# A change to a kernel

A Trainium2 kernel in raw Bass. Each change is traced through the code before it is run; then its result is given, and at the end why.

## The inputs

From the reference program:

~~~python
D_MODEL = 1024
BATCH = 1
SEQ = 256
DEPTH = 1
D_MIX = D_MODEL
D_A = D_MIX // 2
D_B = D_MIX - D_A
N_HEADS_A = 8
HEAD_DIM_A = D_A // N_HEADS_A
N_GROUPS_B = 8
GROUP_DIM_B = D_B // N_GROUPS_B
CHUNK = 128
CONV_WIDTH = 31
D_IN = 2 * D_A + 2 * D_B
D_FF = -(-8 * D_MODEL // (3 * 256)) * 256
N_MOD = 6
EPS = 1e-6
CHUNK_2 = 64
MIX_WIDTH = D_MODEL
POOL_WIDTH = MIX_WIDTH // 2
POOL_WINDOWS = (2, 4, 8, 16)
POOL_GROUP = POOL_WIDTH // len(POOL_WINDOWS)
ATTN_HEADS = 8
HEAD_DIM = (MIX_WIDTH - POOL_WIDTH) // ATTN_HEADS
ATTN_WIDTH = ATTN_HEADS * HEAD_DIM
IDX_HEADS = 8
IDX_DIM = 64
TOPK_MAX = 256
Q_BLOCK = 128
ROPE_THETA = 10000.0
MEM_TOKENS = 256
MEM_HEADS = 4
MEM_HEAD_DIM = 128
MEM_WIDTH = MEM_HEADS * MEM_HEAD_DIM
N_GROUPS = 4
EXPERTS_PER_GROUP = 8
EXPERT_FF = 256
TOP_K_EXPERTS = 2
OFF_POOL = 0
OFF_Q = OFF_POOL + POOL_WIDTH
OFF_K = OFF_Q + ATTN_WIDTH
OFF_V = OFF_K + ATTN_WIDTH
OFF_QI = OFF_V + ATTN_WIDTH
OFF_KI = OFF_QI + IDX_HEADS * IDX_DIM
def setup_inputs(seed=0):
    out = dict(first_inputs(seed))
    for name, value in second_inputs(seed + 1).items():
        if name != "x":
            out[name + "_2"] = value
    return out
def setup_inputs(seed=0):
    import zlib
    import numpy as np
    out = dict(_drawn_inputs(seed))
    spreads = {}
    factors = {'a_ln_g': 3.538,
     'a_ln_b': 6.143,
     'b_conv_b': 2.86,
     'b_gn_b': 3.435,
     'mix_norm_2': 3.475,
     'pool_scale_2': 3.772,
     'q_norm_2': 8.0,
     'k_norm_2': 8.0,
     'idx_k_norm_2': 3.271,
     'xattn_norm_2': 8.0,
     'mem_norm_2': 8.0,
     'xattn_q_norm_2': 8.0,
     'xattn_k_norm_2': 8.0,
     'ffn_norm_2': 3.016,
     'router_group_b_2': 3.31,
     'router_expert_b_2': 6.293}
    for name, (base, spread) in spreads.items():
        noise = np.random.default_rng([zlib.crc32(name.encode()), seed]).standard_normal(out[name].shape)
        drawn = base * np.exp(spread * noise) if base else spread * noise
        out[name] = __import__('jax').numpy.asarray(drawn.astype(out[name].dtype))
    for name, factor in factors.items():
        out[name] = (out[name] * factor).astype(out[name].dtype)
    return out
~~~

## The kernel

This version passes the check below. Parts that the changes do not touch are left out, as marked.

~~~python
from contextlib import ExitStack
import numpy as np
import concourse.bass as bass
from concourse import mybir
F32 = mybir.dt.float32
F32R = mybir.dt.float32r
ALU = mybir.AluOpType
ACT = mybir.ActivationFunctionType
AX = mybir.AxisListType
P = 128
NT = 2
D = 1024
EPS = 1e-6
TAPS = 31
DFF = 2816
NZ = 2632
SLOTS = 8
UNITS = 3
# ... lines 19 to 22 left out
class Engine:
    def __init__(self, sem):
        self.sem, self.count, self.items = sem, 0, []
    def do(self, fn, *args, after=(), signal=True, **kw):
        if signal:
            self.count += 1
        if len(args) == 1 and isinstance(args[0], ByRound):
            args = args[0].args
        self.items.append((fn, args, kw, flat(after), signal))
        return (self.sem, self.count) if signal else None
    def dma(self, fn, dst, src, sem, after=()):
        self.items.append((fn, (dst, src), {}, flat(after), sem))
    def last(self):
        return (self.sem, self.count)
    def emit_round(self, eng, i, per_round):
        seen = {}
        for fn, args, kw, after, signal in self.items:
            for sem, value in after:
                if seen.get(id(sem), -1) < value:
                    eng.wait_ge(sem, i * per_round[id(sem)] + (value + 1))
                    seen[id(sem)] = value
# ... lines 44 to 46 left out
            if signal is True:
                ins.then_inc(self.sem, 1)
            elif signal:
                ins.then_inc(signal, 16)
    def emit(self, eng):
        seen = {}
        for fn, args, kw, after, signal in self.items:
            for sem, value in after:
                if seen.get(id(sem), 0) < value:
                    eng.wait_ge(sem, value)
                    seen[id(sem)] = value
            ins = fn(*args, **kw)
            if signal is True:
                ins.then_inc(self.sem, 1)
# ... lines 61 to 73 left out
        self.view, self.ready, self.free = view, token, None
def bc(ap, axis, shape):
    return ap.unsqueeze(axis).to_broadcast(shape)
class Unit:
    def __init__(self, chunk, view, last):
        self.chunk, self.view, self.last = chunk, view, last
        self.hi = self.lo = self.ready = None
def build(nc, A, out):
    ctx = ExitStack()
    with ctx:
        def sb(name, shape, dt=F32, where=ctx):
            return where.enter_context(nc.sbuf_tensor(name, shape, dt))
        def sem(name):
            return ctx.enter_context(nc.semaphore(name))
        ring = sb("ring", [P, SLOTS, 2048])
        X = sb("X", [P, NT, D])
        XN = sb("XN", [P, NT, D])
        ident = sb("ident", [P, P])
        ones = sb("ones", [P, P])
        Z = sb("Z", [P, NT, NZ])
        SR = sb("SR", [P, 2, 8, 256])
        QT = sb("QT", [P, 4, 256])
        KT = sb("KT", [P, 4, 256])
        PT = sb("PT", [P, 8, 2, P])
        YT = sb("YT", [P, 8, 256])
        KM = sb("KM", [P, 4, 256])
        VM = sb("VM", [P, NT, 512])
        gcol = sb("gcol", [P, 7, 8])
# ... lines 102 to 105 left out
        ss = sb("ss", [P, NT, 2])
        rs = sb("rs", [P, NT])
        most = sb("most", [P, 1], mybir.dt.int32)
        first = ExitStack()
        AH = sb("AH", [P, 8, 256], F32R, first)
        AL = sb("AL", [P, 8, 256], F32R, first)
# ... lines 112 to 115 left out
        CN = sb("CN", [P, 3, 512], F32, first)
        JK = sb("JK", [P, 512], F32, first)
        KI = XN[:, 1, 0:256]
        cr = sb("cr", [P, 8, 32], F32, first)
        colv = sb("colv", [P, 5, 8], F32, first)
        ccol = sb("ccol", [P, 8], F32, first)
# ... lines 122 to 127 left out
        xqk = sb("xqk", [P, 2], F32, first)
        mst = sb("mst", [P, 16], F32, first)
        ps = [ctx.enter_context(nc.psum_tensor(f"ps{i}", [P, 512], F32)) for i in range(8)]
        pe, v, a, g = (Engine(sem(n)) for n in ("s_pe", "s_dve", "s_act", "s_pool"))
        slots = [ring[:, i, :] for i in range(SLOTS)]
        slot_sem = [sem(f"s_slot{i}") for i in range(16)]
        slot_count = [0] * 16
        slot_last = [None] * 16
        slot_turn = [0]
# ... lines 137 to 144 stand in the diff
            s = slot_turn[0] % len(slots)
            slot_turn[0] += 1
            dmas = [(dst(slots[s]), src) for dst, src in parts]
            slot_count[s] += 16 * len(dmas)
            c = Chunk(slots[s], (slot_sem[s], slot_count[s]))
            stream.append((slot_last[s], dmas, s))
            slot_last[s] = c
            return c
        def kn(k, n):
            return lambda s: s[:, 0:k * n].rearrange("p (k n) -> p k n", k=k)
        def rows8(w, c0, n, k0, nk):
# ... lines 156 to 158 left out
        def half(w, n, kh, rows=rows8):
            return load(rows(w, 512 * n, 512, 4 * kh, 4))
        small = []
        def const(dst, src, s):
            small.append((dst, src, s))
        def vop(fn, *args, after=(), chain=True, **kw):
            own = v.last() if chain and v.count else None
            return v.do(fn, *args, after=[own, after], **kw)
        def aop(fn, *args, after=(), chain=True, **kw):
            own = a.last() if chain and a.count else None
            return a.do(fn, *args, after=[own, after], **kw)
        def gop(fn, *args, after=(), chain=True, **kw):
            own = g.last() if chain and g.count else None
            return g.do(fn, *args, after=[own, after], **kw)
        mm, tr = nc.tensor.matmul, nc.tensor.transpose
# ... lines 174 to 188 stand in the diff
        const(YT[0:8, 4, 0:P], A["a_spatial_b"].rearrange("o h t -> (o h) t"), s_c2)
        const(QT[:, :, :].rearrange("p k n -> p (k n)").rearrange("p (h s) -> p h s", h=8),
              A["a_spatial_w"].rearrange("o h t s -> t (o h) s"), s_c2)
        const(gcol[0:64, 6, :], A["out_norm_a_g"].rearrange("o (p k) -> p (o k)", k=8), s_c2)
        const(gcol[64:128, 6, :], A["out_norm_b_g"].rearrange("o (p k) -> p (o k)", k=8), s_c2)
        C2 = 16 * 7
        for i, n in ((2, "mix_norm_2"), (3, "xattn_norm_2")):
            const(gcol[:, i, :], A[n].rearrange("o (k p) -> p (o k)", p=P), s_c3)
        const(rope[:, 0, :, :], A["cos"].rearrange("(t p) d -> p t d", p=P), s_c3)
        const(rope[:, 1, :, :], A["sin"].rearrange("(t p) d -> p t d", p=P), s_c3)
        for i, n in enumerate(("q_norm_2", "k_norm_2", "idx_k_norm_2")):
            const(hn[:, i, :], A[n].to_broadcast([P, 64]), s_c3)
        const(pscol[:, :], A["pool_scale_2"].rearrange("o (g p) -> p (o g)", p=P), s_c3)
        const(wr[:, :, 0:4], A["router_group_w_2"].rearrange("o (p k) n -> p (o k) n", p=P), s_c3)
        const(wr[:, :, 4:36], A["router_expert_w_2"].rearrange("o (p k) n -> p (o k) n", p=P), s_c3)
# ... lines 204 to 210 stand in the diff
        t_one = gop(nc.gpsimd.memset, ones[:, :], 1.0)
        wsv = QT[:, :, :].rearrange("p k n -> p (k n)").rearrange("p (h s) -> p h s", h=8)
        t_ws = gop(nc.gpsimd.affine_select, out=wsv, in_=wsv, compare_op=ALU.is_ge, fill=0.0, base=0,
                   pattern=[[0, 8], [-1, P]], channel_multiplier=1, after=c2)
        def rstd(dst, src, n, after):
            vop(ts, dst, src, 1.0 / n, EPS, ALU.mult, ALU.add, after=after)
            t = aop(act, dst, dst, ACT.Sqrt, after=v.last(), chain=False)
            return vop(nc.vector.reciprocal, dst, dst, after=t)
        ss_free = [None]
        def squares(t, n, after):
            return aop(act, JK[:, :], X[:, t, 512 * n:512 * n + 512], ACT.Square,
                       accum_out=ss[:, t, n:n + 1], after=[after, ss_free[0]])
# ... lines 223 to 226 left out
        def scaled(ready):
            out_ = []
            for t in range(NT):
                if t:
                    out_.append(aop(act, XN[:, t, :], X[:, t, :], ACT.Copy, scale=rs[:, t:t + 1],
                                    after=[ready], chain=False))
                else:
# ... lines 234 to 240 stand in the diff
                for k in (2 * kk, 2 * kk + 1):
                    for t in range(NT):
                        last = k % 2 == 1 and t == 1
                        tok = pe.do(tr, ps[b][:, (k % 2) * 256 + t * P:(k % 2) * 256 + (t + 1) * P],
                                    src(t)[:, cols(k)], ident[:, :], signal=last,
                                    after=[ready[t] if isinstance(ready, list) else ready, t_id, bank_free[b]])
                jobs.append((kk, b, tok))
            return jobs
        cols128 = lambda k: slice(P * k, P * k + P)
        def turn_out(jobs, dst, scale, shift, after, engine="both"):
            done = {}
            for kk, b, tok in jobs:
                these = []
                for k in (2 * kk, 2 * kk + 1):
                    src = ps[b][:, (k % 2) * 256:(k % 2) * 256 + 256]
                    on_act = engine == "act" or (engine == "both" and kk % 2)
                    w = [tok, after]
                    if on_act:
                        if shift is None:
                            these.append(aop(act, dst[:, k, :], src, ACT.Copy, scale=scale[:, k:k + 1],
                                             after=w, chain=False))
                        else:
                            these.append(aop(act, dst[:, k, :], src, ACT.Identity, scale=scale[:, k:k + 1],
                                             bias=shift[:, k:k + 1], after=w, chain=False))
                    elif shift is None:
                        these.append(vop(ts, dst[:, k, :], src, scale[:, k:k + 1], None, ALU.mult,
                                         after=w, chain=False))
                    else:
                        these.append(vop(ts, dst[:, k, :], src, scale[:, k:k + 1], shift[:, k:k + 1],
                                         ALU.mult, ALU.add, after=w, chain=False))
                bank_free[b] = these
                done[kk] = these
            return done
        op_free = [None]
        def split(src, done, kks=range(4)):
            ready = {}
            for kk in kks:
                ks = slice(2 * kk, 2 * kk + 2)
                t1 = aop(act, AH[:, ks, :], src[:, ks, :], ACT.Copy, after=[done[kk], op_free[0]], chain=False)
                t2 = vop(tt, AL[:, ks, :], src[:, ks, :], AH[:, ks, :].bitcast(F32), ALU.subtract,
                         after=[t1, op_free[0]], chain=False)
                ready[2 * kk] = ready[2 * kk + 1] = [t1, t2]
            return ready
        units = []
        n_split, n_used = [0], [0]
        unit_free = [None] * UNITS
# ... lines 287 to 293 left out
        def ahead(unit, m=UNITS - 1):
            if unit is not None:
                n_used[0] = units.index(unit) + 1
            upto = n_used[0] - 1 + m
            while n_split[0] <= min(upto, len(units) - 1):
                u = units[n_split[0]]
                i = n_split[0] % UNITS
                w = u.view.shape[1]
                u.index = i
                u.hi, u.lo = HI[:, i, 0:w], LO[:, i, 0:w]
                t1 = aop(act, u.hi, u.view, ACT.Copy, after=[u.chunk.ready, unit_free[i]], chain=False)
                u.ready = vop(tt, u.lo, u.view, u.hi.bitcast(F32), ALU.subtract, after=[t1, unit_free[i]],
                              chain=False)
                if u.last:
                    u.chunk.free = u.ready
                n_split[0] += 1
        def exact(dst, lh, ll, rh, rl, start, stop, after, signal=False):
            pe.do(mm, dst, lh, rh, start=start, stop=False, signal=False, after=after)
            pe.do(mm, dst, lh, rl, start=False, stop=False, signal=False)
            return pe.do(mm, dst, ll, rh, start=False, stop=stop, signal=signal)
        def declare(w, ns, rows, nk=8, k0=0):
            out_ = []
            for n in ns:
                us = []
                for kh in range(nk // 4):
                    c = load(rows(w, 512 * n, 512, k0 + 4 * kh, 4))
# ... lines 320 to 326 stand in the diff
                    for t in range(NT):
                        pe.do(mm, ps[bb[t]][:, :], ones[0:1, :], bias.view[0:1, 512 * n:512 * n + 512], start=True,
                              stop=False, signal=False, after=[bias.ready, t_one, bank_free[bb[t]]])
                for i, u in enumerate(us):
                    ahead(u)
                    for t in range(NT):
                        for j in range(2):
# ... lines 334 to 341 left out
                            if t == 0:
                                first_tok = tok
                    unit_free[u.index] = tok
                    if background is not None:
                        next(background, None)
                for t in range(NT):
                    bank_free[bb[t]] = evac(n, t, bb[t], (first_tok, evac_tok)[t])
# ... lines 349 to 440 stand in the diff
                r = 32 * (j0 + h)
                for k in range(8):
                    tok = pe.do(mm, ps[b][64 * h:64 * h + 64, k:k + 1], CN[r:r + 1, q, k:512:8],
                                ones[r:r + 1, 0:1], start=True, stop=True, signal=(k == 7),
                                after=[ready, bank_free[b]])
            t = aop(act, colv[:, dst, :], ps[b][:, 0:8], ACT.Copy, after=[tok, free], chain=False)
            bank_free[b] = t
            return t
        def spread(q, j0, ready, n):
            b = take()
            r = 32 * (j0 + n)
            tok = pe.do(mm, ps[b][:, :], ones[r:r + 1, :], CN[r:r + 1, q, :], start=True, stop=True,
                        after=[ready, bank_free[b]])
# ... lines 454 to 466 stand in the diff
                            ALU.add, after=[t_m1, t_sh1, t_xt], chain=False) for k in (2 * kk, 2 * kk + 1)]
        t_op = split(XT, done)
        BC = XN[:, :, :].rearrange("p t (a n) -> p (t a) n", n=512)
        bcs = []
        for i, n in enumerate(("a_ln_g", "a_ln_b", "b_gn_g", "b_gn_b")):
            bcs.append((BC[:, i, :], A[n].to_broadcast([P, 512]), s_bc))
        t_bc = (s_bc, 64)
        Zf = Z[:, :, :].rearrange("p t n -> p (t n)")
        U = Zf[:, 0:1024].rearrange("p (t n) -> p t n", t=2)
        V = Zf[:, 1024:2048].rearrange("p (t n) -> p t n", t=2)
        Y = Zf[:, 2048:4096].rearrange("p (t n) -> p t n", t=2)
        TM = Zf[:, 4096:5120].rearrange("p (t n) -> p t n", t=2)
        YC = flat2(SR[:, 0, :, :])[:, 0:4 * 286].rearrange("p (c n) -> p c n", c=4)
# ... lines 480 to 483 left out
        for ct in range(4):
            tok = pe.do(tr, ps[b][:, 32 * ct:32 * ct + TAPS], YT[0:TAPS, ct, 0:P], ident[0:TAPS, 0:TAPS],
                        signal=False, after=[c2, t_id, bank_free[b]])
        tok = pe.do(tr, ps[b][:, 128:136], YT[0:8, 4, 0:P], ident[0:8, 0:8])
        t_ytfree = tok
# ... lines 489 to 491 left out
        bank_free[b] = [t_cw, t_bs]
        WT = flat2(KT[:, :, :]).rearrange("p (h s) -> p h s", h=8)
        t_wT = []
        for hh in range(2):
            b = take()
            for h in range(4):
                tok = pe.do(tr, ps[b][:, h * P:(h + 1) * P], wsv[:, 4 * hh + h, :], ident[:, :],
                            signal=(h == 3), after=[t_ws, bank_free[b]])
            t = aop(act, WT[:, 4 * hh:4 * hh + 4, :], ps[b][:, :].rearrange("p (h s) -> p h s", h=4), ACT.Copy,
# ... lines 501 to 530 stand in the diff
                     after=[toks[1, ct], c2], chain=False)
            t2 = vop(stt, YC[:, ct, 30:286], ps[b][:, 0:256], bcol[:, ct:ct + 1], SG[:, ct, :],
# ... lines 533 to 538 stand in the diff
                for ct in range(4):
                    src = YC[:, ct, j:j + 256]
                    if j == 0:
                        prev[ct] = vop(ts, CV[:, ct, :], src, cw[:, ct, 0:1], cw[:, ct, 31:32], ALU.mult, ALU.add,
                                       after=[t_y[ct], t_cw, c2, t_pad], chain=False)
# ... lines 544 to 569 stand in the diff
                ALU.add, after=[tok, t_bs], chain=False)
            bank_free[b] = v.last()
# ... lines 572 to 585 stand in the diff
        tm4 = TM[:, :, :].rearrange("p t (c d) -> p t c d", c=8)
        bbs = []
        for t in range(NT):
            b = take()
            for ct in range(4):
                tok = pe.do(tr, ps[b][:, ct * P:(ct + 1) * P], CV[:, ct, t * P:(t + 1) * P], ident[:, :],
                            signal=(ct == 3), after=[prev, bank_free[b]])
# ... lines 593 to 620 left out
        jobs = turn_in(lambda t: Y[:, t, :], v.last())
        t_op = split(YT, turn_out(jobs, YT, gcol[:, 6, :], None, [c1, c2, t_ytfree]))
# ... lines 623 to 658 left out
        t_xn = scaled([t_r, t_bcfree, g.last()])
# ... lines 660 to 662 left out
        jobs = turn_in(lambda t: XN[:, t, :], t_xn)
        t_op = split(YT, turn_out(jobs, YT, colv[:, 4, :], colv[:, 2, :], [t_m2, t_sh2]))
# ... lines 665 to 680 left out
        for i in range(NPAIR + 1):
            if i < NPAIR:
# ... lines 683 to 690 left out
                bb = [take(range(4)), take(range(4))]
# ... lines 692 to 723 left out
        op_free[0] = tok
# ... lines 725 to 739 left out
        nfg.free = v.last()
# ... lines 741 to 750 left out
        jobs = turn_in(lambda t: X[:, t, :], t_x, cols=cols128)
        t_op = split(YT, turn_out(jobs, YT, gcol[:, 2, :], None, c3))
# ... lines 753 to 760 left out
        CG = RT[:, 0:384].rearrange("p (i t d) -> p i t d", i=3, t=2)
        SN = RT[:, 384:768].rearrange("p (i t d) -> p i t d", i=3, t=2)
# ... lines 763 to 823 left out
        unit_free[u.index] = tok
        bg = chainof(heads(2048, 8, 4, rope[:, 0], rope[:, 1], False),
                     heads(2560, 1, 5, CG[:, 2], SN[:, 2], True), mark("qi", box))
        s_k = declare(w2, [2], rows128)
        project(s_q, t_op, z_out, background=bg)
        for _ in bg:
# ... lines 830 to 834 left out
        bg = chainof(heads(512, 8, 1, CG[:, 0], SN[:, 0], True), mark("q", box))
        s_v = declare(w2, [3], rows128)
        s_u = declare(w2, [0], rows128)
        project(s_k, t_op, z_out, background=bg)
# ... lines 839 to 849 left out
        QI = YT[:, 4:8, :]
        t_qiT = turn_heads(2048, QI, box["qi"])
        b = take()
        for r in range(2):
            for t in range(NT):
                tok = pe.do(tr, ps[b][0:64, 256 * r + P * t:256 * r + P * t + P], Z[:, t, 2560:2624],
                            ident[:, :], signal=(t == 1), after=[box["qi"], bank_free[b]])
        aop(act, KI[0:64, :], ps[b][0:64, 0:256], ACT.Copy, after=tok, chain=False)
# ... lines 858 to 864 stand in the diff
                    h = 4 * quad + 2 * i + par
                    tok = pe.do(mm, ps[bb[par]][:, 256 * i:256 * i + W], lhs[64 * par:64 * par + 64, h // 2, P * t:P * t + P],
                                rhs(par, h, W), start=True, stop=True, after=[ready, bank_free[bb[par]]])
            return bb, tok
        R0 = flat2(SR[:, 1, 0:4, :]).rearrange("p (h n) -> p h n", h=8)
        R1 = PT[:, :, :, :].rearrange("p a b c -> p (a b c)").rearrange("p (h n) -> p h n", h=8)
        t_rel = [None, None]
        for t in range(NT):
            W = P * (t + 1)
            R_ = (R0, R1)[t]
            for quad in range(2):
                bb, tok = pair_scores(t, W, QI, lambda par, h, w: KI[64 * par:64 * par + 64, 0:w], [t_qiT, t_ki], quad)
                for par in range(2):
                    src = ps[bb[par]][:, :].rearrange("p (i n) -> p i n", i=2)[:, :, 0:W]
# ... lines 879 to 881 left out
        def index_scores():
            last = [None, None]
            for h in range(8):
                for t in range(NT):
                    W = P * (t + 1)
# ... lines 887 to 896 left out
            for t in range(NT):
                W = P * (t + 1)
                last[t] = vop(nc.vector.memset, SX[0:64, 0, t, W - 64:W], FILL, after=last[t], chain=False)
            for r in range(8):
                for t in range(NT):
                    W = P * (t + 1)
                    last[t] = vop(nc.vector.max, st[:, 48 + 8 * t:56 + 8 * t], SX[:, 0, t, 0:W], after=last[t],
                                  chain=False)
                for t in range(NT):
                    W = P * (t + 1)
# ... lines 907 to 910 left out
            for t in range(NT):
                W = P * (t + 1)
# ... lines 913 to 915 left out
        bg = chainof(bg, heads(1024, 8, 2, CG[:, 1], SN[:, 1], True), mark("k", box), index_scores())
        project(s_v, t_op, z_out, background=bg)
        project(s_u, t_op, z_out, background=bg)
# ... lines 919 to 921 left out
        s_pool = declare(w_o2, [0, 1], rows128, nk=4)
# ... lines 923 to 925 left out
        bb, tk = [], []
        for gi in range(4):
# ... lines 928 to 935 left out
        pm.free = tok
        for gi in range(4):
# ... lines 938 to 944 left out
        pw.free = tok2
        for _ in range(4):
            next(bg, None)
        t_op = split(YT, pool_done, kks=(0, 1))
        project(s_pool, t_op, added(False), background=bg)
        for _ in bg:
# ... lines 951 to 959 left out
        def softmax_start(t, nh, W, ready):
# ... lines 961 to 963 left out
            for h in range(nh):
                t_e = aop(act, SC_[:, h, 0:W], SC_[:, h, 0:W], ACT.Exp, bias=st[:, o + 8 + h:o + 9 + h],
                          accum_out=st[:, o + 16 + h:o + 17 + h], after=v.last(), chain=False)
            return t_e
        def softmax_end(t, nh, t_e, nk, values, vready, dst, ob, PT_, free):
# ... lines 969 to 972 left out
            for h0 in range(0, nh, per):
# ... lines 974 to 980 left out
                src = ps[b][:, :].rearrange("p (i k n) -> p i k n", i=per, k=nk)
# ... lines 982 to 1029 left out
        t1, t_otr = turn_rows(4, t_o)
        t_op = split(YT, {2: t1, 3: t1}, kks=(2, 3))
        project(s_attn, t_op, added(), k0=4)
# ... lines 1033 to 1036 left out
        jobs = turn_in(lambda t: X[:, t, :], t_x, cols=cols128)
        t_op = split(YT, turn_out(jobs, YT, gcol[:, 3, :], None, c3))
        t_rs = row_scale()
        QS = Z[:, :, 0:512]
# ... lines 1041 to 1051 left out
        t_qk, _ = heads_turned(QS, v.last(), QT, xqk[:, 0:1])
# ... lines 1053 to 1069 left out
        t1, t_otr = turn_rows(0, t_o)
        t_op = split(YT, {0: t1, 1: t1}, kks=(0, 1))
# ... lines 1072 to 1083 left out
        t_xn = scaled([t_r, t_xw, t_otr])
        jobs = turn_in(lambda t: XN[:, t, :], t_xn)
# ... lines 1086 to 1110 left out
        gop(nc.gpsimd.iota, desc, pattern=[[-1, 8]], base=8, channel_multiplier=0,
            allow_small_or_imprecise_dtypes=True, after=[tok, t_xw])
        gop(nc.gpsimd.iota, iot128, pattern=[[1, P]], base=0, channel_multiplier=0,
            allow_small_or_imprecise_dtypes=True)
        gop(nc.gpsimd.memset, tri, 1.0)
        gop(nc.gpsimd.affine_select, out=tri, in_=tri, compare_op=ALU.is_gt, fill=0.0, base=0,
            pattern=[[1, P]], channel_multiplier=-1)
# ... lines 1118 to 1144 left out
        aop(act, w2t, w2t, ACT.Exp, after=v.last())
        vop(ts, w1t, w2t, 1.0, None, ALU.add, after=a.last())
# ... lines 1147 to 1162 left out
        tok = pe.do(mm, ps[b][:, 32:64], ones[:, :], As[:, 0, :], start=False, stop=True)
        pe.do(mm, ps[b][:, 64:96], ones[:, :], As[:, 0, :], start=True, stop=False, signal=False)
        tok = pe.do(mm, ps[b][:, 64:96], ones[:, :], As[:, 1, :], start=False, stop=True)
# ... lines 1166 to 1168 left out
        bank_free[b] = vop(tt, rk, rk, ps[b][:, 0:64].rearrange("p (t e) -> p t e", t=2), ALU.add, after=tok)
# ... lines 1170 to 1286 left out
        W = {}
# ... lines 1288 to 1308 left out
        tok = combine(*pend_c)
# ... lines 1310 to 1315 left out
        lp, lv, la, lg = (Engine(sem(n)) for n in ("r_pe", "r_dve", "r_act", "r_sp"))
        s_w = sem("r_load")
# ... lines 1318 to 1330 left out
        start = [(lp.sem, 0), (lv.sem, 0), (la.sem, 0)]
# ... lines 1332 to 1376 left out
        per_round = {id(lp.sem): lp.count, id(lv.sem): lv.count, id(la.sem): la.count, id(s_w): 48}
        s_out = sem("s_out")
        s_go = sem("s_go")
# ... lines 1380 to 1385 left out
        def _(sp):
            for before, dmas, s in stream:
                for sm, val in flat(before.free) if before else []:
                    sp.wait_ge(sm, val)
                for dst, src in dmas:
                    sp.dma_start(dst, src).then_inc(slot_sem[s], 16)
# ... lines 1392 to 1395 left out
            with sp.If(many > CAP):
                sp.sem_inc(s_go, 1)
                with sp.Fori(0, NEXP) as i:
                    sp.wait_ge(lp.sem, i * lp.count + 1)
                    e = i
                    sp.dma_start(kn(8, 256)(wg_), W_g[bass.ds(e, 1)].rearrange("o (p k) f -> p (o k) f", p=P)).then_inc(s_w, 16)
                    sp.dma_start(kn(8, 256)(wu_), W_u[bass.ds(e, 1)].rearrange("o (p k) f -> p (o k) f", p=P)).then_inc(s_w, 16)
                    sp.dma_start(kn(2, D)(wd_), W_d[bass.ds(e, 1)].rearrange("o (p j) d -> p (o j) d", p=P)).then_inc(s_w, 16)
                sp.wait_ge(lv.sem, NEXP * lv.count + 1)
# ... lines 1405 to 1407 left out
        def _(pool):
            g.emit(pool)
            with pool.If(more(pool) > CAP):
                pool.wait_ge(s_go, 1)
                for sm in (lp.sem, lv.sem, la.sem, s_w):
                    pool.sem_inc(sm, 1)
        @block.scalar
        def _(eng):
            for dst, src, s in small:
                eng.dma_start(dst, src, allow_slow_non_contiguous=True).then_inc(s, 16)
# ... lines 1418 to 1451 left out
def kernel(**inputs):
# ... lines 1453 to 1459 left out
    for name in _INS + sorted(tables):
        arr = _np.ascontiguousarray(inputs[name] if name in inputs else tables[name])
        arrays[f"in_{name}_dram"] = arr
        args[name] = nc.dram_tensor(f"in_{name}_dram", arr.shape, _mybir.dt.from_np(arr.dtype),
# ... lines 1464 to 1472 left out
~~~

## The check

Each version is built for the chip and then run in the instruction-level simulator with its race detector on. The run must end, and the outputs must be finite and agree with the reference within bounds. A version can fail by a data race, a semaphore race, a deadlock, NaN or inf, wrong values, a read of memory that it has not written, or a refusal by the build. The simulator fills memory that was never written with NaN and refuses most reads of bytes that still belong to an earlier tile. The race detector takes semaphore waits and drains, with what follows from them, as order. Queue order serves between TensorE's matmuls and transposes, except in the row-tile case below; on another engine it does not order a compute instruction's write after an earlier compute instruction's read, whatever the distance. It also counts as data races, when nothing orders them, two engines on one PSUM bank and 32-partition quadrant, reads included; two matmuls from different row tiles of one tiling mode into one bank and quadrant; and two Pool instructions in which different Q7 cores both read or both write the same 16 partitions, the cores being counted from each operand's start partition. A wait on an engine's compute instruction covers its earlier compute instructions. Most reads of SBUF or PSUM bytes last written under another tensor's name are refused, padding included.

## Change 1, to the kernel above

~~~diff
--- before.py
+++ after.py
@@ -137,8 +137,9 @@
         stream = []
         bank_free = [None] * 8
         turn = [0]
-        def take(banks=range(8)):
-            banks = list(banks)
+        pool_banks = [list(range(8))]
+        def take(banks=None):
+            banks = list(banks or pool_banks[0])
             turn[0] += 1
             return banks[turn[0] % len(banks)]
         def load(*parts):
@@ -174,15 +175,16 @@
         act = nc.scalar.activation
         tt, ts, stt = nc.vector.tensor_tensor, nc.vector.tensor_scalar, nc.vector.scalar_tensor_tensor
         red, copy = nc.vector.tensor_reduce, nc.vector.tensor_copy
+        s_c0, s_cb, s_cb2 = sem("s_c0"), sem("s_cb"), sem("s_cb2")
         s_c1, s_c2, s_c3, s_bc = sem("s_c1"), sem("s_c2"), sem("s_c3"), sem("s_bc")
         p8 = lambda w: w.rearrange("(p k) -> p k", p=P)
+        const(ccol[:, :], A["c"].rearrange("o (p k) -> p (o k)", p=P), s_c0)
         const(X[:, :, :], A["x"].rearrange("o (t p) d -> p (o t) d", p=P), s_c1)
-        const(ccol[:, :], A["c"].rearrange("o (p k) -> p (o k)", p=P), s_c1)
         for i, n in ((4, "mem_norm_2"), (0, "norm1_g"), (1, "norm2_g"), (5, "ffn_norm_2")):
             const(gcol[:, i, :], p8(A[n].rearrange("o d -> (o d)")), s_c1)
         const(xqk[:, 0:1], A["xattn_q_norm_2"].rearrange("o p -> p o"), s_c1)
         const(xqk[:, 1:2], A["xattn_k_norm_2"].rearrange("o p -> p o"), s_c1)
-        C1 = 16 * 8
+        C1 = 16 * 7
         const(bcol[:, :], A["b_in"][0, 1024:2048].rearrange("(k p) -> p k", p=P), s_c2)
         const(YT[0:TAPS, 0:4, 0:P], A["b_conv_w"].rearrange("o j (c p) -> (o j) c p", p=P), s_c2)
         const(cw[:, :, 31], A["b_conv_b"].rearrange("o (c p) -> p (o c)", p=P), s_c2)
@@ -204,7 +206,12 @@
         const(rb[:, 0:4], A["router_group_b_2"].to_broadcast([P, 4]), s_c3)
         const(rb[:, 4:36], A["router_expert_b_2"].to_broadcast([P, 32]), s_c3)
         C3 = 16 * 12
-        c1, c2, c3 = (s_c1, C1), (s_c2, C2), (s_c3, C3)
+        c0, c1, c2, c3 = (s_c0, 16), (s_c1, C1), (s_c2, C2), (s_c3, C3)
+        t_cn = gop(nc.gpsimd.memset, CN[:, :, :], 0.0)
+        for q in range(3):
+            g.dma(nc.gpsimd.dma_start, CN[0:P:32, q, :],
+                  A["ada_b"][0, 2048 * q:2048 * q + 2048].rearrange("(j n) -> j n", j=4), s_cb, after=t_cn)
+        t_cb = (s_cb, 48)
         gop(nc.gpsimd.memset, ident[:, :], 0.0)
         t_id = gop(nc.gpsimd.affine_select, out=ident[:, :], in_=ident[:, :], compare_op=ALU.not_equal,
                    fill=1.0, base=0, pattern=[[-1, P]], channel_multiplier=1)
@@ -234,7 +241,7 @@
                     out_.append(vop(ts, XN[:, t, :], X[:, t, :], rs[:, t:t + 1], None, ALU.mult, after=ready,
                                     chain=False))
             return out_
-        def turn_in(src, ready, cols=lambda k: slice(k, D, 8), kks=range(4), banks=range(8)):
+        def turn_in(src, ready, cols=lambda k: slice(k, D, 8), kks=range(4), banks=None):
             jobs = []
             for kk in kks:
                 b = take(banks)
@@ -320,7 +327,7 @@
                     us += cut(c, 2048)
                 out_.append((n, us))
             return out_
-        def project(strips, ready, evac, bias=None, background=None, k0=0, banks=range(8)):
+        def project(strips, ready, evac, bias=None, background=None, k0=0, banks=None):
             for n, us in strips:
                 bb = [take(banks), take(banks)]
                 if bias is not None:
@@ -349,92 +356,24 @@
             op_free[0] = tok
             return tok
         flat2 = lambda ap: ap.rearrange("p a b -> p (a b)")
-        cm = load((kn(2, D), A["mem_2"].rearrange("o (t p) d -> p (o t) d", p=P)))
-        w_kv = A["xattn_wkv_2"].rearrange("o k n -> (o k) n")
-        kv_strips = declare(w_kv, [0, 1], rows8)
-        MX = cm.view[:, 0:2048].rearrange("p (t d) -> p t d", t=2)
-        HM = PT[:, :, :, :].rearrange("p a b c -> p (a b c)").rearrange("p (k n) -> p k n", k=8)
-        for t in range(NT):
-            for n in range(2):
-                t_x2 = squares(t, n, c1)
-        for t in range(NT):
-            for n in range(2):
-                aop(act, JK[:, :], MX[:, t, 512 * n:512 * n + 512], ACT.Square,
-                    accum_out=mst[:, 2 * t + n:2 * t + n + 1], after=[cm.ready])
-        vop(tt, rs[:, :], ss[:, :, 0], ss[:, :, 1], ALU.add, after=t_x2)
-        ss_free[0] = v.last()
-        rstd(rs[:, :], rs[:, :], D, None)
-        t_xn = scaled(v.last())
-        m4 = mst[:, 0:4].rearrange("p (t n) -> p t n", t=2)
-        vop(tt, mst[:, 4:6], m4[:, :, 0], m4[:, :, 1], ALU.add, after=a.last())
-        rstd(mst[:, 4:6], mst[:, 4:6], D, None)
-        t_mx = [aop(act, MX[:, 0, :], MX[:, 0, :], ACT.Copy, scale=mst[:, 4:5], after=v.last(), chain=False),
-                vop(ts, MX[:, 1, :], MX[:, 1, :], mst[:, 5:6], None, ALU.mult)]
-        jobs = turn_in(lambda t: MX[:, t, :], t_mx)
-        cm.free = jobs[-1][2]
-        t_mT = split(HM, turn_out(jobs, HM, gcol[:, 4, :], None, c1))
-        KS = Z[:, :, 0:512]
-        ahead(None, 3)
-        def kv_out(n, t, b, tok):
-            if n == 0:
-                for h in range(4):
-                    aop(act, JK[:, P * h:P * h + P], ps[b][:, P * h:P * h + P], ACT.Square,
-                        accum_out=mst[:, 8 + 4 * t + h:9 + 4 * t + h], after=[tok], chain=(h == 0))
-                return aop(act, KS[:, t, :], ps[b][:, :], ACT.Copy, after=tok, chain=False)
-            return aop(act, VM[:, t, :], ps[b][:, :], ACT.Copy, after=tok, chain=False)
-        jobs = turn_in(lambda t: XN[:, t, :], t_xn)
-        XT = SR[:, 0, :, :]
-        t_xt = []
-        for kk, b, tok in jobs:
-            t1 = vop(copy, XT[:, 2 * kk:2 * kk + 2, :], ps[b][:, :].rearrange("p (k n) -> p k n", k=2), after=tok,
-                     chain=False)
-            bank_free[b] = t1
-            t_xt.append(t1)
-        t_xnfree = jobs[-1][2]
-        project(kv_strips[0:1], t_mT, kv_out)
-        rstd(mst[:, 8:16], mst[:, 8:16], P, a.last())
-        for t in range(NT):
-            k3 = KS[:, t, :].rearrange("p (h d) -> p h d", h=4)
-            vop(tt, k3, k3, bc(mst[:, 8 + 4 * t:12 + 4 * t], 2, [P, 4, P]), ALU.mult, chain=(t == 0))
-        t_ks = v.last()
-        project(kv_strips[1:2], t_mT, kv_out)
-        t_vm = a.last()
-        def heads_turned(src, ready, dst, scale):
-            for hh in range(2):
-                b = take()
-                for h in (2 * hh, 2 * hh + 1):
-                    for t in range(NT):
-                        tok = pe.do(tr, ps[b][:, (h % 2) * 256 + t * P:(h % 2) * 256 + t * P + P],
-                                    src[:, t, P * h:P * h + P], ident[:, :], signal=(h % 2 == 1 and t == 1),
-                                    after=[ready, bank_free[b]])
-                bank_free[b] = aop(act, dst[:, 2 * hh:2 * hh + 2, :], ps[b][:, :].rearrange("p (h n) -> p h n", h=2),
-                                   ACT.Copy, scale=scale, after=[tok, c3], chain=False)
-            return a.last(), tok
-        t_km, t_kst = heads_turned(KS, t_ks, KM, xqk[:, 1:2])
-        t_sil = aop(act, ccol[:, :], ccol[:, :], ACT.Silu, after=c1)
+        t_sil = aop(act, ccol[:, :], ccol[:, :], ACT.Silu, after=c0)
         t_cr = vop(copy, cr[:, :, :], bc(ccol[:, :], 2, [P, 8, 32]), after=t_sil)
-        def ada_load(w, bias, q):
-            row = load((lambda s: s[0:1, 0:2048], bias[:, 2048 * q:2048 * q + 2048]))
-            return row, [[half(w, 4 * q + j, kh) for j in range(4)] for kh in range(2)]
-        def ada(loaded, dst, dst_free):
-            b = take()
-            row, css = loaded
-            for j in range(4):
-                row.free = pe.do(mm, ps[b][32 * j:32 * j + 32, :], ones[0:1, 0:32], row.view[0:1, 512 * j:512 * j + 512],
-                                 start=True, stop=False, after=[row.ready, t_one, bank_free[b]])
-            for kh in range(2):
-                cs = css[kh]
-                for k in range(4):
-                    for j in range(4):
-                        last = kh == 1 and k == 3
-                        tok = pe.do(mm, ps[b][32 * j:32 * j + 32, :], cr[:, 4 * kh + k, :],
-                                    cs[j].view[:, k * 512:(k + 1) * 512], start=False, stop=last,
-                                    signal=(k == 3), after=[t_cr, cs[j].ready])
-                        if k == 3:
-                            cs[j].free = tok
-            t = aop(act, CN[:, dst, :], ps[b][:, :], ACT.Copy, after=[tok, dst_free], chain=False)
-            bank_free[b] = t
-            return t
+        pool_banks[0] = list(range(7))
+        def ada_half(w, q, kh):
+            return (q, kh, [half(w, 4 * q + j, kh) for j in range(4)])
+        def ada(part, dst=None, bias=None):
+            q, kh, cs = part
+            for k in range(4):
+                for j in range(4):
+                    tok = pe.do(mm, ps[7][32 * j:32 * j + 32, :], cr[:, 4 * kh + k, :],
+                                cs[j].view[:, k * 512:(k + 1) * 512], start=(kh == 0 and k == 0),
+                                stop=(kh == 1 and k == 3), signal=(k == 3), after=[t_cr, cs[j].ready, bank_free[7]])
+                    if k == 3:
+                        cs[j].free = tok
+            if kh == 1:
+                bank_free[7] = vop(tt, CN[:, dst, :], ps[7][:, :], CN[:, dst, :], ALU.add, after=[tok, bias],
+                                   chain=False)
+                return bank_free[7]
         def columns(q, j0, ready, dst, free=None):
             b = take()
             for h in range(2):
@@ -454,13 +393,64 @@
             return b, tok
         def modscale(dst, sc, gi, after):
             return vop(stt, colv[:, dst, :], colv[:, sc, :], 1.0, gcol[:, gi, :], ALU.add, ALU.mult, after=after)
-        t_q0 = ada(ada_load(A["ada_w"], A["ada_b"], 0), 0, None)
+        def heads_turned(src, ready, dst, scale):
+            for hh in range(2):
+                b = take()
+                for h in (2 * hh, 2 * hh + 1):
+                    for t in range(NT):
+                        tok = pe.do(tr, ps[b][:, (h % 2) * 256 + t * P:(h % 2) * 256 + t * P + P],
+                                    src[:, t, P * h:P * h + P], ident[:, :], signal=(h % 2 == 1 and t == 1),
+                                    after=[ready, bank_free[b]])
+                bank_free[b] = aop(act, dst[:, 2 * hh:2 * hh + 2, :], ps[b][:, :].rearrange("p (h n) -> p h n", h=2),
+                                   ACT.Copy, scale=scale, after=[tok, c3], chain=False)
+            return a.last(), tok
+        p1 = ada_half(A["ada_w"], 0, 0)
+        p2 = ada_half(A["ada_w"], 0, 1)
         w_in = A["w_in"].rearrange("o k n -> (o k) n")
+        in_v = declare(w_in, [2], rows8)
+        p3 = ada_half(A["ada_w"], 1, 0)
+        in_g = declare(w_in, [3], rows8)
         brow = load((lambda s: s[0:1, 0:1024], A["b_in"][:, 0:1024]))
-        in_strips = declare(w_in, range(4), rows8)
+        in_u = declare(w_in, [1], rows8)
+        p4 = ada_half(A["ada_w"], 1, 1)
+        cm = load((kn(2, D), A["mem_2"].rearrange("o (t p) d -> p (o t) d", p=P)))
+        in_w = declare(w_in, [0], rows8)
+        p5 = ada_half(A["ada_w"], 2, 0)
+        w_kv = A["xattn_wkv_2"].rearrange("o k n -> (o k) n")
+        kv_k = declare(w_kv, [0], rows8)
+        p6 = ada_half(A["ada_w"], 2, 1)
+        kv_v = declare(w_kv, [1], rows8)
+        p7 = ada_half(A["ada_f_w"], 0, 0)
+        p8_ = ada_half(A["ada_f_w"], 0, 1)
+        out_strips = declare(A["w_out"].rearrange("o k n -> (o k) n"), [0, 1], rows8)
+        for t in range(NT):
+            for n in range(2):
+                t_x2 = squares(t, n, c1)
+        vop(tt, rs[:, :], ss[:, :, 0], ss[:, :, 1], ALU.add, after=t_x2)
+        ss_free[0] = v.last()
+        rstd(rs[:, :], rs[:, :], D, None)
+        t_xn = scaled(v.last())
+        ada(p1)
+        jobs = turn_in(lambda t: XN[:, t, :], t_xn)
+        XT = SR[:, 0, :, :]
+        t_xt = []
+        for kk, b, tok in jobs:
+            t1 = vop(copy, XT[:, 2 * kk:2 * kk + 2, :], ps[b][:, :].rearrange("p (k n) -> p k n", k=2), after=tok,
+                     chain=False)
+            bank_free[b] = t1
+            t_xt.append(t1)
+        t_xnfree = jobs[-1][2]
+        t_q0 = ada(p2, 0, t_cb)
+        def spread(q, j0, ready, n):
+            b = take()
+            r = 32 * (j0 + n)
+            tok = pe.do(mm, ps[b][:, :], ones[r:r + 1, :], CN[r:r + 1, q, :], start=True, stop=True,
+                        after=[ready, bank_free[b]])
+            return b, tok
+        t_sc1 = columns(0, 2, t_q0, 1)
         t_sh1 = columns(0, 0, t_q0, 0)
-        t_sc1 = columns(0, 2, t_q0, 1)
         t_m1 = modscale(4, 1, 0, [t_sc1, c1])
+        ahead(None, 2)
         done = {}
         for kk in range(4):
             done[kk] = [vop(ts, XT[:, k, :], XT[:, k, :], colv[:, 4, k:k + 1], colv[:, 0, k:k + 1], ALU.mult,
@@ -501,30 +491,25 @@
                     after=tok, chain=False)
             bank_free[b] = t
             t_wT.append(t)
-        t_u = {}
-        def in_out(n, t, b, tok):
-            t_u[n, t] = aop(act, (U, V)[n][:, t, :], ps[b][:, :], ACT.Gelu, after=[tok, t_kst], chain=False)
-            return t_u[n, t]
-        project([in_strips[0], in_strips[1]], t_op, in_out, bias=brow)
-        brow.free = op_free[0]
-        for dst, src, s in bcs:
-            a.dma(nc.scalar.dma_start, dst, src, s, after=t_xnfree)
         t_y = []
         bb = [take() for _ in range(4)]
         toks = {}
-        for i, (n, us) in enumerate(in_strips[2:4]):
-            for q, u in enumerate(us):
-                ahead(u)
-                for ct in range(4):
-                    for j in range(2):
-                        k = 2 * q + j
-                        x = slice(512 * j + P * ct, 512 * j + P * ct + P)
-                        tok = exact(ps[bb[ct]][:, 256 * i:256 * i + 256], u.hi[:, x], u.lo[:, x], AH[:, k, :],
-                                    AL[:, k, :], k == 0, k == 7, [t_op[k], u.ready, bank_free[bb[ct]]],
-                                    signal=(j == 1))
-                    toks[i, ct] = tok
-                unit_free[u.index] = tok
-        op_free[0] = tok
+        def by_channel(strips, i):
+            for n, us in strips:
+                for q, u in enumerate(us):
+                    ahead(u)
+                    for ct in range(4):
+                        for j in range(2):
+                            k = 2 * q + j
+                            x = slice(512 * j + P * ct, 512 * j + P * ct + P)
+                            tok = exact(ps[bb[ct]][:, 256 * i:256 * i + 256], u.hi[:, x], u.lo[:, x], AH[:, k, :],
+                                        AL[:, k, :], k == 0, k == 7, [t_op[k], u.ready, bank_free[bb[ct]]],
+                                        signal=(j == 1))
+                        toks[i, ct] = tok
+                    unit_free[u.index] = tok
+        by_channel(in_v, 0)
+        ada(p3)
+        by_channel(in_g, 1)
         for ct in range(4):
             b = bb[ct]
             t1 = aop(act, SG[:, ct, :], ps[b][:, 256:512], ACT.Sigmoid, bias=bcol[:, 4 + ct:5 + ct],
@@ -533,6 +518,8 @@
                      ALU.add, ALU.mult, after=[t1, c2, t_pad], chain=False)
             bank_free[b] = [t1, t2]
             t_y.append(t2)
+        for dst, src, s in bcs:
+            a.dma(nc.scalar.dma_start, dst, src, s, after=t_xnfree)
         prev = [None] * 4
         def taps(lo, hi):
             for j in range(lo, hi):
@@ -544,26 +531,56 @@
                     else:
                         prev[ct] = vop(stt, CV[:, ct, :], src, cw[:, ct, j:j + 1], CV[:, ct, :], ALU.mult, ALU.add,
                                        after=prev[ct], chain=False)
+        def tap_steps(n):
+            for j in range(0, TAPS, n):
+                taps(j, min(j + n, TAPS))
+                yield
+        t_u = {}
+        def in_out(n, t, b, tok):
+            t_u[n, t] = aop(act, (U, V)[n][:, t, :], ps[b][:, :], ACT.Gelu, after=[tok], chain=False)
+            return t_u[n, t]
+        bg = tap_steps(2)
+        project(in_u, t_op, in_out, bias=brow, background=bg)
+        t_q1 = ada(p4, 1, t_cb)
         for t in range(NT):
             vop(nc.vector.bn_stats, st[:, 8 + 6 * t:14 + 6 * t], V[:, t, :], after=t_u[1, t], chain=False)
         for t in range(NT):
             vop(nc.vector.bn_aggr, st[:, 20 + 2 * t:22 + 2 * t], st[:, 8 + 6 * t:14 + 6 * t], chain=(t == 0))
         vop(ts, st[:, 24:26], st[:, 21:24:2], 1.0, EPS, ALU.mult, ALU.add)
         t1 = aop(act, st[:, 24:26], st[:, 24:26], ACT.Sqrt, after=v.last(), chain=False)
-        taps(0, 3)
+        next(bg)
         vop(nc.vector.reciprocal, st[:, 24:26], st[:, 24:26], after=t1)
-        t_mix = []
+        t_v = []
         for t in range(NT):
             vop(ts, V[:, t, :], V[:, t, :], st[:, 20 + 2 * t:21 + 2 * t], st[:, 24 + t:25 + t],
                 ALU.subtract, ALU.mult, chain=(t == 0))
             gop(nc.gpsimd.tensor_tensor, V[:, t, :], V[:, t, :], BC[:, 0, :], ALU.mult, after=[v.last(), t_bc])
-            t_v = gop(nc.gpsimd.tensor_tensor, V[:, t, :], V[:, t, :], BC[:, 1, :], ALU.add)
+            t_v.append(gop(nc.gpsimd.tensor_tensor, V[:, t, :], V[:, t, :], BC[:, 1, :], ALU.add))
+        MX = cm.view[:, 0:2048].rearrange("p (t d) -> p t d", t=2)
+        HM = PT[:, :, :, :].rearrange("p a b c -> p (a b c)").rearrange("p (k n) -> p k n", k=8)
+        for t in range(NT):
+            for n in range(2):
+                aop(act, JK[:, :], MX[:, t, 512 * n:512 * n + 512], ACT.Square,
+                    accum_out=mst[:, 2 * t + n:2 * t + n + 1], after=[cm.ready])
+        m4 = mst[:, 0:4].rearrange("p (t n) -> p t n", t=2)
+        vop(tt, mst[:, 4:6], m4[:, :, 0], m4[:, :, 1], ALU.add, after=a.last())
+        rstd(mst[:, 4:6], mst[:, 4:6], D, None)
+        t_mx = [aop(act, MX[:, t, :], MX[:, t, :], ACT.Copy, scale=mst[:, 4 + t:5 + t], after=v.last(), chain=False)
+                for t in range(NT)]
+        project(in_w, t_op, in_out, bias=brow, background=bg)
+        brow.free = op_free[0]
+        jobs = turn_in(lambda t: MX[:, t, :], t_mx)
+        cm.free = jobs[-1][2]
+        t_mT = split(HM, turn_out(jobs, HM, gcol[:, 4, :], None, c1, engine="act"))
+        ada(p5)
+        t_mix = []
+        for t in range(NT):
             b = take()
             for h in range(8):
                 tok = pe.do(mm, ps[b][:, 64 * h:64 * h + 64], WT[:, h, :], V[:, t, 64 * h:64 * h + 64],
-                            start=True, stop=True, signal=(h == 7), after=[t_v, t_wT, bank_free[b]])
+                            start=True, stop=True, signal=(h == 7), after=[t_v[t], t_wT, bank_free[b]])
             t_mix.append((b, tok))
-        taps(3, 14)
+        next(bg)
         for t, (b, tok) in enumerate(t_mix):
             y3 = Y[:, t, 0:512].rearrange("p (h d) -> p h d", h=8)
             vop(tt, y3, ps[b][:, :].rearrange("p (h d) -> p h d", h=8), bc(bs[:, :], 2, [P, 8, 64]),
@@ -572,14 +589,32 @@
             gop(nc.gpsimd.tensor_tensor, Y[:, t, 0:512], Y[:, t, 0:512], U[:, t, :], ALU.mult,
                 after=[v.last(), t_u[0, t]])
             aop(act, JK[:, :], Y[:, t, 0:512], ACT.Square, accum_out=st2[:, t:t + 1], after=g.last())
-        taps(14, TAPS)
-        l1 = ada_load(A["ada_w"], A["ada_b"], 1)
-        t_q1 = ada(l1, 1, None)
-        t_q2 = ada(ada_load(A["ada_w"], A["ada_b"], 2), 2, None)
+        KS = flat2(YT[:, 0:4, :]).rearrange("p (t n) -> p t n", t=2)
+        def kv_out(n, t, b, tok):
+            if n == 0:
+                for h in range(4):
+                    aop(act, JK[:, P * h:P * h + P], ps[b][:, P * h:P * h + P], ACT.Square,
+                        accum_out=mst[:, 8 + 4 * t + h:9 + 4 * t + h], after=[tok], chain=(h == 0))
+                return aop(act, KS[:, t, :], ps[b][:, :], ACT.Copy, after=[tok, t_ytfree], chain=False)
+            return aop(act, VM[:, t, :], ps[b][:, :], ACT.Copy, after=tok, chain=False)
+        project(kv_k, t_mT, kv_out, background=bg)
+        t_q2 = ada(p6, 2, t_cb)
+        rstd(mst[:, 8:16], mst[:, 8:16], P, a.last())
+        for t in range(NT):
+            k3 = KS[:, t, :].rearrange("p (h d) -> p h d", h=4)
+            vop(tt, k3, k3, bc(mst[:, 8 + 4 * t:12 + 4 * t], 2, [P, 4, P]), ALU.mult, chain=(t == 0))
+        t_ks = v.last()
+        project(kv_v, t_mT, kv_out, background=bg)
+        for _ in bg:
+            pass
+        t_vm = a.last()
+        t_km, t_kst = heads_turned(KS, t_ks, KM, xqk[:, 1:2])
+        a.dma(nc.scalar.dma_start, CN[0:P:32, 0, :], A["ada_f_b"][0, 0:2048].rearrange("(j n) -> j n", j=4), s_cb2,
+              after=[t_sh1, t_sc1])
+        ada(p7)
         t_sh2 = columns(1, 2, t_q1, 2)
         t_sc2 = columns(2, 0, t_q2, 3)
-        t_q3 = ada(ada_load(A["ada_f_w"], A["ada_f_b"], 0), 0, [t_sh1, t_sc1])
-        out_strips = declare(A["w_out"].rearrange("o k n -> (o k) n"), [0, 1], rows8)
+        t_q3 = ada(p8_, 0, (s_cb2, 16))
         sg_ = st[:, 32:48].rearrange("p (t c) -> p t c", t=2)
         sv_ = st[:, 48:64].rearrange("p (t c) -> p t c", t=2)
         yb4 = Y[:, :, 512:1024].rearrange("p t (c d) -> p t c d", c=8)
@@ -858,7 +893,7 @@
         t_ki = aop(act, KI[64:128, :], ps[b][0:64, 256:512], ACT.Copy, after=tok, chain=False)
         bank_free[b] = t_ki
         SX = XN[:, 0, :].rearrange("p (a t n) -> p a t n", a=2, t=2)
-        def pair_scores(t, W, lhs, rhs, ready, quad, banks=range(8)):
+        def pair_scores(t, W, lhs, rhs, ready, quad, banks=None):
             bb = [take(banks), take(banks)]
             for i in range(2):
                 for par in range(2):
~~~

### Trace

1. Hunks in order.
- take/turn_in/project/pair_scores: the default banks become `pool_banks[0]`.
- Constants: new s_c0, s_cb and s_cb2; `ccol` moves to s_c0; C1 is 16*7.
- CN: Pool memset, then three bias DMAs into rows 0, 32, 64 and 96.
- Memory-token block: moved later. `ada` is rebuilt in halves on `ps[7]`, with the bias added by Vector.
- Loads: re-ordered among p1..p8_, in_v, in_g, brow, in_u, cm, in_w, kv_k, kv_v and out_strips.
- `by_channel`: runs first, then in_u, then in_w, with taps as background.
- KS moves from Z to `YT[:, 0:4, :]`.
- CN[.., 0, ..] is refilled from `ada_f_b` by an ACT-queue DMA.

2. Semaphore totals. s_c1 carries X (1), four gcol entries and two xqk entries, so 7*16 = 112 = C1. s_c0 gets one DMA, 16. s_cb gets three, 48, and every user waits for 48, so no partial count is relied on. s_cb2 gets one, 16. All match their waits.

3. Is CN ordered? The bias DMAs carry `after=t_cn`, and the waits are met in order on the Pool queue. The add `vop(tt, CN[:, dst, :], ps[7][:, :], CN[:, dst, :], ALU.add, after=[tok, bias]` waits for 48, which follows the memset. It has one PSUM input and one SBUF input, so the operands are legal. Row 32j receives ada_b[2048q+512j+n], matching `half(w, 4 * q + j, kh)`. For the refill, `after=[t_sh1, t_sc1]` are the copies that follow the TensorE reads of CN q=0. The second add waits on (s_cb2, 16). Rows other than 32j then hold an old sum, but `columns` and `spread` read only r = 32*(j0+..). This closes.

4. Does the split accumulation on ps[7] survive? `start=(kh == 0 and k == 0)` is issued once per j, each j being its own quadrant 32j..32j+31. Stop comes at kh=1, k=3. Between halves nothing else may start in bank 7. `pool_banks[0] = list(range(7))` precedes the first `take()`, and the visible explicit list is `range(4)`. The next group waits on `bank_free[7]`, set by the add. The four `bb` banks of by_channel lie in 0..6, so ada(p3) does not disturb them.

5. Ring accounting comes next, since each load waits for the chunk eight loads earlier in the same slot: `s = slot_turn[0] % len(slots)`, `stream.append((slot_last[s], dmas, s))`, with `before.free` read at emission. A strip with nk=8 makes nk//4 = 2 loads, an ada half makes 4, and brow and cm make one each. Numbers L and slots L % 8:
- p1 L0-3 (slots 0-3), p2 L4-7 (4-7)
- in_v L8-9 (0,1), p3 L10-13 (2-5)
- in_g L14-15 (6,7), brow L16 (0)
- in_u L17-18 (1,2), p4 L19-22 (3-6)
- cm L23 (7), in_w L24-25 (0,1)
- p5 L26-29, kv_k L30-31, p6 L32-35, kv_v L36-37, p7 L38-41, p8_ L42-45, out L46-49.

6. First trips. L8 and L9 wait for cs[0] and cs[1] of p1, freed in ada(p1). L10-11 wait for p1, L12-15 for p2. L16 (brow) waits for L8, freed by the split of unit 1, which `ahead(None, 2)` emits. Those splits need only L8. L17 waits for L9, whose last unit (3) is split by the ahead at unit 1. L18-21 wait for L10-13, freed in ada(p3), which comes before in_g. L22 and L23 wait for L14 and L15, freed by in_g splits. So in_v, p3 and in_g run.

7. Middle trip: in_u, units 8..11. The ahead at unit 8 splits unit 10 and at unit 9 splits unit 11; both come from L18, which p3 released. The ahead at unit 10 splits unit 12, the first unit of in_w, from L24, with `after=[u.chunk.ready, ...]` on ACT.

8. What does L24 wait for? Its slot is 0, and the previous occupant is L16, brow. The only visible assignment is `brow.free = op_free[0]`, placed after `project(in_w, t_op, in_out, bias=brow, background=bg)`. project ends with `op_free[0] = tok`, so the token is the last matmul of in_w. sync therefore holds L24 on `sp.wait_ge(sm, val)` until in_w's matmuls finish.

9. Can in_w finish without L24? Its matmuls wait for unit 12's split, and the ACT copy that makes `u.hi` waits for L24's slot_sem. Cycle: L24 load → in_w's last matmul → split of unit 12 → L24 load. Could the slot count be other than 8? `slots = [ring[:, i, :] for i in range(SLOTS)]` with SLOTS = 8 is printed. The 16 slot semaphores hint at more slots later, but the lines that would add them are not printed, and much of SBUF is still held by `first` buffers at this point. In the old order the load eight after brow was the second chunk of strip 3, while brow was freed after strips 0 and 1, so no cycle existed. The new placement of brow between in_g and in_u removes that distance.

10. Does another queue break the knot? The sync loads are emitted in stream order, so L25 onward stop too. ACT is FIFO and blocks at unit 12's copy. TensorE first completes in_u's unit 10, whose operands were split earlier. Unit 11 was also split before the block, so in_u's matmuls can end. Its Gelu evacuations sit behind the blocked copy on ACT. Nothing can raise PE's count to the end of in_w.

11. Remaining places, briefly. MX squares wait for cm.ready (L23), which is loaded before L24. KS in YT waits for `t_ytfree` and is read by `heads_turned` before the later turn_out into YT; its release toward that write is not traced further. HM is filled by ACT only, through `engine="act"`. bcs DMAs wait on `t_xnfree`, the last XN transpose. XT is overwritten by YC only behind all t_op splits. No fault is visible ahead of unit 12.

12. Weighing. The cycle between brow's slot and in_w's first chunk does not depend on timing. Later hazards cannot be reached before it, and the bias, bank 7 and semaphore totals close. The forecast is a hang at the load of in_w's first chunk, found by a stopped simulator.

Verdict before the run: it deadlocks (chance of passing: 4 in 100).

### Result

The version failed with a data race.

~~~text
RaceCondition: Single-core race (core 0)
READ(ones) without proper synchronization with prior op WRITE(ones) which is Pool instruction #12, but this READ is only synchronized with Pool instructions through #11.
Prior Instruction I-516 :  PL Memset wait:S[s_pool]>=3 out=[dt.float32@ones_set:[[128, 128], [1, 128]]] mode=Const constant=1065353216  update:S[s_pool]++1
Current Instruction I-3581 :  PE Matmult wait:S[s_dve]>=10 out=[dt.float32@ps5_set:[[512, 64], [1, 1]]] in=[dt.float32@ones_set+8192:[[128, 1], [1, 1]], dt.float32@CN_set+98304:[[1536, 1], [8, 64]]] start_tensor_calc=True stop_tensor_calc=True tile_size=(32, 64) tile_position=(64, 0) 
~~~

## Trying a fix

The message says that matmul I-3581 reads `ones` (and `CN_set`) while it is ordered only behind Pool #11, not behind Pool #12, the memset of `ones`, which itself waits for s_pool>=3. Those three Pool counts are the memsets of `CN` and `ident` and the `affine_select` behind `t_id`; `t_one` is the fourth. The CN read at `k:512:8` and tile_position (64, 0) match `columns(0, 2, t_q0, 1)`, whose `after` has no `t_one`. Old `ada` read `ones` for its bias after `t_one`; the change removed that matmul. The readers can name `t_one`, so it goes into `columns` and the effective `spread`. Trace steps 8 and 9 also hold: brow's slot blocks in_w's first load, eight loads later. Loading brow after in_u puts p5 there instead.

~~~diff
--- before.py
+++ after.py
@@ -382,5 +382,5 @@
                     tok = pe.do(mm, ps[b][64 * h:64 * h + 64, k:k + 1], CN[r:r + 1, q, k:512:8],
                                 ones[r:r + 1, 0:1], start=True, stop=True, signal=(k == 7),
-                                after=[ready, bank_free[b]])
+                                after=[ready, t_one, bank_free[b]])
             t = aop(act, colv[:, dst, :], ps[b][:, 0:8], ACT.Copy, after=[tok, free], chain=False)
             bank_free[b] = t
@@ -411,6 +411,6 @@
         p3 = ada_half(A["ada_w"], 1, 0)
         in_g = declare(w_in, [3], rows8)
+        in_u = declare(w_in, [1], rows8)
         brow = load((lambda s: s[0:1, 0:1024], A["b_in"][:, 0:1024]))
-        in_u = declare(w_in, [1], rows8)
         p4 = ada_half(A["ada_w"], 1, 1)
         cm = load((kn(2, D), A["mem_2"].rearrange("o (t p) d -> p (o t) d", p=P)))
@@ -446,5 +446,5 @@
             r = 32 * (j0 + n)
             tok = pe.do(mm, ps[b][:, :], ones[r:r + 1, :], CN[r:r + 1, q, :], start=True, stop=True,
-                        after=[ready, bank_free[b]])
+                        after=[ready, t_one, bank_free[b]])
             return b, tok
         t_sc1 = columns(0, 2, t_q0, 1)
~~~

`columns` now waits for the fourth Pool signal, which covers the memset of `ones`. brow becomes load 18 in slot 2, behind a p3 chunk freed before in_u. Loads 24 and 25 then wait only for in_u splits, and load 26, the first of p5, waits for the end of in_w, which does not need it. Later loads close by the same count. The risk is a further race in left-out buffers, such as where `CV` and `SG` lie against `HM` in `PT`. Chance of passing: 62 in 100.

The patched version passed the check.

The run confirms the patched version passes the check; it was not run on a chip. `t_one` in `columns` cures the reported race, while in `spread` it adds no wait once `columns` has waited. The move of brow was not tested alone: counted from the code it breaks the cycle, and in return p5's first load waits for in_w's end. The earlier, shadowed `spread` still lacks `t_one`, without effect.

## Why change 1 failed

The Trainium skill's overview and architecture page state the rule: engines run unsynchronized, and order between them comes only through semaphores. A wait on `t_id` does not cover the later memset. Before the change, the first matmul of old `ada` carried `t_one` on TensorE's queue ahead of `columns`.

A chip lacks this order too. Whether it would read stale bytes depends on timing: the memset very likely lands long before the weight loads that `t_q0` needs (not run).

For the ring, a load must not wait for a release that itself needs that load. In the passing kernel brow was released before the strip that needed its slot's next chunk.

The trace in hindsight. Step 11, "No fault is visible ahead of unit 12", was false, and step 12 rested on it. Step 3 checked who writes `CN` for `columns` but did not ask who orders its other operand, `ones`. The removed `ada` carried `after=[row.ready, t_one, bank_free[b]]`, and no step listed the waits that went with it. In the new code the first printed TensorE wait that covers the memset of `ones` is the one on `t_ws`, a later Pool instruction, at the transposes of `wsv`; the first to name `t_one` is the bias matmul of `project(in_u, ...)`. Both come after the first `columns` call.

The cycle of steps 7 to 10 recounts correctly, but it lies later than that call, so the race came first. No run showed it on its own. The patched version lacks it: brow takes L18, so L24 and L25 follow L16 and L17, the chunks of in_u. Their last units, 9 and 11 (counted with two units to a chunk; `cut` itself is left out), are split before ACT reaches unit 12's copy.

To carry over. When a change deletes an instruction that was the first on its engine to wait for a constant's writer, list its waits and check that every later reader of that constant on that engine is still ordered after the writer: by its own wait, by an earlier wait on its queue, or through another engine's instruction that is itself ordered after the writer. A wait on an earlier instruction of the writing engine does not cover a later write.
